# LayerNorm channel-mean reduction of the conformer branch moved from an fp32 ones-matmul to split f32r ones-matmuls, with hi/lo producers on ScalarE and GpSimd

A Trainium2 kernel in raw Bass, reviewed for correctness before it was run.

## The reference

~~~python
import jax, jax.numpy as jnp
from jax import lax
import numpy as np
D_MODEL = 1024
BATCH = 1
SEQ = 512
DEPTH = 2
GROUP_WIDTH = D_MODEL // 4
N_GROUP_HEADS = 4
HEAD_DIM = GROUP_WIDTH // N_GROUP_HEADS
SC_KERNEL = 3
CF_KERNEL = 31
FFN_KERNEL = 3
MOBA_BLOCK = 256
MOBA_TOPK = 3
QUERY_BLOCK = 128
ROPE_THETA = 500000.0
ROPE_DIM = HEAD_DIM // 4
MLA_Q_RANK = 3 * GROUP_WIDTH // 2
MLA_KV_RANK = GROUP_WIDTH // 2
MLA_NOPE_DIM = HEAD_DIM
MLA_ROPE_DIM = HEAD_DIM // 2
MLA_V_DIM = HEAD_DIM
D_FF = ((8 * D_MODEL // 3 + 127) // 128) * 128
EPS = 1e-6
NEG = -1e30
SC_COLS = 3 * GROUP_WIDTH
CF_COLS = 2 * GROUP_WIDTH
MOBA_COLS = 3 * GROUP_WIDTH
MLA_COLS = MLA_Q_RANK + MLA_KV_RANK + MLA_ROPE_DIM
IN_COLS = SC_COLS + CF_COLS + MOBA_COLS + MLA_COLS
SPLITS = (SC_COLS, SC_COLS + CF_COLS, SC_COLS + CF_COLS + MOBA_COLS)
MIX_WIDTH = 4 * GROUP_WIDTH
kernel_name = "hybrid_parallel_conv_moba_mla_block"
def rmsnorm(x, g):
    xf = x.astype(jnp.float32)
    y = xf * lax.rsqrt(jnp.mean(xf * xf, axis=-1, keepdims=True) + EPS)
    return (y * g.astype(jnp.float32)).astype(x.dtype)
def layernorm(x, g, b):
    xf = x.astype(jnp.float32)
    mu = jnp.mean(xf, axis=-1, keepdims=True)
    xc = xf - mu
    y = xc * lax.rsqrt(jnp.mean(xc * xc, axis=-1, keepdims=True) + EPS)
    return (y * g.astype(jnp.float32) + b.astype(jnp.float32)).astype(x.dtype)
def causal_dwconv(x, w):
    k, c = w.shape
    xp = jnp.pad(x, ((0, 0), (k - 1, 0), (0, 0)))
    return lax.conv_general_dilated(xp, w.astype(x.dtype)[:, None, :], (1,), 'VALID',
                                    dimension_numbers=('NWC', 'WIO', 'NWC'),
                                    feature_group_count=c)
def rope_tables(seq, dim):
    inv = 1.0 / (ROPE_THETA ** (jnp.arange(0, dim, 2, dtype=jnp.float32) / dim))
    ang = jnp.arange(seq, dtype=jnp.float32)[:, None] * inv[None, :]
    return jnp.cos(ang), jnp.sin(ang)
def apply_rope(x, cos, sin):
    half = x.shape[-1] // 2
    x1, x2 = x[..., :half], x[..., half:]
    c = cos.astype(x.dtype)
    s = sin.astype(x.dtype)
    return jnp.concatenate([x1 * c - x2 * s, x2 * c + x1 * s], axis=-1)
def merge_chunks(outs):
    nq, b, h, qb, dh = outs.shape
    return jnp.transpose(outs, (1, 0, 3, 2, 4)).reshape(b, nq * qb, h * dh)
def short_conv_mixer(z, w_conv):
    h, b_gate, c_gate = jnp.split(z, 3, axis=-1)
    return b_gate * causal_dwconv(c_gate * h, w_conv)
def conformer_conv_mixer(z, w_conv, b_conv, ln_g, ln_b):
    a, g = jnp.split(z, 2, axis=-1)
    u = a * jax.nn.sigmoid(g)
    u = causal_dwconv(u, w_conv) + b_conv.astype(u.dtype)
    return jax.nn.silu(layernorm(u, ln_g, ln_b))
def moba_attention(z, cos, sin):
    b, s, _ = z.shape
    h, dh = N_GROUP_HEADS, HEAD_DIM
    q, k, v = [t.reshape(b, s, h, dh).transpose(0, 2, 1, 3) for t in jnp.split(z, 3, axis=-1)]
    q = jnp.concatenate([apply_rope(q[..., :ROPE_DIM], cos, sin), q[..., ROPE_DIM:]], axis=-1)
    k = jnp.concatenate([apply_rope(k[..., :ROPE_DIM], cos, sin), k[..., ROPE_DIM:]], axis=-1)
    nb = -(-s // MOBA_BLOCK)
    pad = nb * MOBA_BLOCK - s
    kp = jnp.pad(k, ((0, 0), (0, 0), (0, pad), (0, 0)))
    vp = jnp.pad(v, ((0, 0), (0, 0), (0, pad), (0, 0)))
    kb = kp.reshape(b, h, nb, MOBA_BLOCK, dh)
    vb = vp.reshape(b, h, nb, MOBA_BLOCK, dh)
    kmean = jnp.mean(kb.astype(jnp.float32), axis=3)
    n_sel = min(MOBA_TOPK, nb)
    scale = dh ** -0.5
    bi = jnp.arange(b)[:, None, None, None]
    hi = jnp.arange(h)[None, :, None, None]
    blk_ids = jnp.arange(nb)
    def chunk(c):
        q0 = c * QUERY_BLOCK
        qc = lax.dynamic_slice_in_dim(q, q0, QUERY_BLOCK, axis=2)
        own = q0 // MOBA_BLOCK
        gate = jnp.einsum('bhqd,bhnd->bhqn', qc.astype(jnp.float32), kmean)
        gate = jnp.where(blk_ids < own, gate, -jnp.inf)
        _, idx = lax.top_k(gate, n_sel)
        valid = idx < own
        kg = kb[bi, hi, idx]
        vg = vb[bi, hi, idx]
        s_sel = jnp.einsum('bhqd,bhqnkd->bhqnk', qc, kg).astype(jnp.float32) * scale
        s_sel = jnp.where(valid[..., None], s_sel, NEG)
        k_own = lax.dynamic_slice_in_dim(kp, own * MOBA_BLOCK, MOBA_BLOCK, axis=2)
        v_own = lax.dynamic_slice_in_dim(vp, own * MOBA_BLOCK, MOBA_BLOCK, axis=2)
        s_own = jnp.einsum('bhqd,bhkd->bhqk', qc, k_own).astype(jnp.float32) * scale
        qpos = q0 + jnp.arange(QUERY_BLOCK)
        kpos = own * MOBA_BLOCK + jnp.arange(MOBA_BLOCK)
        s_own = jnp.where(kpos[None, :] <= qpos[:, None], s_own, NEG)
        sc = jnp.concatenate([s_sel.reshape(b, h, QUERY_BLOCK, n_sel * MOBA_BLOCK), s_own], axis=-1)
        p = jax.nn.softmax(sc, axis=-1).astype(v.dtype)
        p_sel = p[..., :n_sel * MOBA_BLOCK].reshape(b, h, QUERY_BLOCK, n_sel, MOBA_BLOCK)
        p_own = p[..., n_sel * MOBA_BLOCK:]
        return (jnp.einsum('bhqnk,bhqnkd->bhqd', p_sel, vg)
                + jnp.einsum('bhqk,bhkd->bhqd', p_own, v_own))
    return merge_chunks(lax.map(chunk, jnp.arange(s // QUERY_BLOCK)))
def mla_attention(z, g_q, g_kv, w_uq, w_ukv, cos, sin):
    b, s, _ = z.shape
    h = N_GROUP_HEADS
    cq, ckv, kr = jnp.split(z, (MLA_Q_RANK, MLA_Q_RANK + MLA_KV_RANK), axis=-1)
    q = (rmsnorm(cq, g_q) @ w_uq).reshape(b, s, h, MLA_NOPE_DIM + MLA_ROPE_DIM).transpose(0, 2, 1, 3)
    q_nope = q[..., :MLA_NOPE_DIM]
    q_rope = apply_rope(q[..., MLA_NOPE_DIM:], cos, sin)
    kv = (rmsnorm(ckv, g_kv) @ w_ukv).reshape(b, s, h, MLA_NOPE_DIM + MLA_V_DIM).transpose(0, 2, 1, 3)
    k_nope = kv[..., :MLA_NOPE_DIM]
    v = kv[..., MLA_NOPE_DIM:]
    k_rope = apply_rope(kr, cos, sin)
    scale = (MLA_NOPE_DIM + MLA_ROPE_DIM) ** -0.5
    kpos = jnp.arange(s)
    def chunk(c):
        q0 = c * QUERY_BLOCK
        qn = lax.dynamic_slice_in_dim(q_nope, q0, QUERY_BLOCK, axis=2)
        qr = lax.dynamic_slice_in_dim(q_rope, q0, QUERY_BLOCK, axis=2)
        sc = (jnp.einsum('bhqd,bhkd->bhqk', qn, k_nope)
              + jnp.einsum('bhqd,bkd->bhqk', qr, k_rope)).astype(jnp.float32) * scale
        qpos = q0 + jnp.arange(QUERY_BLOCK)
        sc = jnp.where(kpos[None, :] <= qpos[:, None], sc, NEG)
        p = jax.nn.softmax(sc, axis=-1).astype(v.dtype)
        return jnp.einsum('bhqk,bhkd->bhqd', p, v)
    return merge_chunks(lax.map(chunk, jnp.arange(s // QUERY_BLOCK)))
def conv_ffn_block(h, w_up, w_conv, w_down):
    u = causal_dwconv(h @ w_up, w_conv)
    g, v = jnp.split(u, 2, axis=-1)
    return (jax.nn.silu(g) * v) @ w_down
def setup_inputs(seed: int = 0) -> dict:
    key = jax.random.key(seed)
    ks = jax.random.split(key, 20)
    f32 = jnp.float32
    def nrm(k, shape, scale):
        return jax.random.normal(k, shape, f32) * scale
    def gain(k, shape):
        return 1.0 + 0.02 * jax.random.normal(k, shape, f32)
    L = DEPTH
    return {
        "x": jax.random.normal(ks[0], (BATCH, SEQ, D_MODEL), f32),
        "norm_mix_pre": gain(ks[1], (L, D_MODEL)),
        "norm_mix_post": gain(ks[2], (L, D_MODEL)),
        "norm_ffn_pre": gain(ks[3], (L, D_MODEL)),
        "norm_ffn_post": gain(ks[4], (L, D_MODEL)),
        "w_in": nrm(ks[5], (L, D_MODEL, IN_COLS), D_MODEL ** -0.5),
        "conv_a": nrm(ks[6], (L, SC_KERNEL, GROUP_WIDTH), SC_KERNEL ** -0.5),
        "conv_b": nrm(ks[7], (L, CF_KERNEL, GROUP_WIDTH), CF_KERNEL ** -0.5),
        "conv_b_bias": nrm(ks[8], (L, GROUP_WIDTH), 0.01),
        "ln_b_gain": gain(ks[9], (L, GROUP_WIDTH)),
        "ln_b_bias": nrm(ks[10], (L, GROUP_WIDTH), 0.01),
        "mla_q_norm": gain(ks[11], (L, MLA_Q_RANK)),
        "mla_kv_norm": gain(ks[12], (L, MLA_KV_RANK)),
        "w_uq": nrm(ks[13], (L, MLA_Q_RANK, N_GROUP_HEADS * (MLA_NOPE_DIM + MLA_ROPE_DIM)), MLA_Q_RANK ** -0.5),
        "w_ukv": nrm(ks[14], (L, MLA_KV_RANK, N_GROUP_HEADS * (MLA_NOPE_DIM + MLA_V_DIM)), MLA_KV_RANK ** -0.5),
        "w_out": nrm(ks[15], (L, MIX_WIDTH, D_MODEL), MIX_WIDTH ** -0.5),
        "w_ffn_up": nrm(ks[16], (L, D_MODEL, 2 * D_FF), D_MODEL ** -0.5),
        "conv_ffn": nrm(ks[17], (L, FFN_KERNEL, 2 * D_FF), FFN_KERNEL ** -0.5),
        "w_ffn_down": nrm(ks[18], (L, D_FF, D_MODEL), D_FF ** -0.5),
    }
def reference(x, norm_mix_pre, norm_mix_post, norm_ffn_pre, norm_ffn_post, w_in,
              conv_a, conv_b, conv_b_bias, ln_b_gain, ln_b_bias, mla_q_norm, mla_kv_norm,
              w_uq, w_ukv, w_out, w_ffn_up, conv_ffn, w_ffn_down):
    seq = x.shape[1]
    cos_c, sin_c = rope_tables(seq, ROPE_DIM)
    cos_d, sin_d = rope_tables(seq, MLA_ROPE_DIM)
    for l in range(DEPTH):
        h = rmsnorm(x, norm_mix_pre[l])
        z = h @ w_in[l]
        z_sc, z_cf, z_moba, z_mla = jnp.split(z, SPLITS, axis=-1)
        y_a = short_conv_mixer(z_sc, conv_a[l])
        y_b = conformer_conv_mixer(z_cf, conv_b[l], conv_b_bias[l], ln_b_gain[l], ln_b_bias[l])
        y_c = moba_attention(z_moba, cos_c, sin_c)
        y_d = mla_attention(z_mla, mla_q_norm[l], mla_kv_norm[l], w_uq[l], w_ukv[l], cos_d, sin_d)
        y = jnp.concatenate([y_a, y_b, y_c, y_d], axis=-1) @ w_out[l]
        x = x + rmsnorm(y, norm_mix_post[l])
        f = conv_ffn_block(rmsnorm(x, norm_ffn_pre[l]), w_ffn_up[l], conv_ffn[l], w_ffn_down[l])
        x = x + rmsnorm(f, norm_ffn_post[l])
    return x
_drawn_inputs = setup_inputs
def setup_inputs(seed=0):
    import zlib
    import numpy as np
    out = dict(_drawn_inputs(seed))
    spreads = {}
    factors = {'norm_ffn_post': 3.274,
     'conv_b_bias': 4.33,
     'ln_b_gain': 10.462,
     'ln_b_bias': 35.045,
     'mla_q_norm': 8.0,
     'mla_kv_norm': 8.0}
    for name, (base, spread) in spreads.items():
        noise = np.random.default_rng([zlib.crc32(name.encode()), seed]).standard_normal(out[name].shape)
        drawn = base * np.exp(spread * noise) if base else spread * noise
        out[name] = __import__('jax').numpy.asarray(drawn.astype(out[name].dtype))
    for name, factor in factors.items():
        out[name] = (out[name] * factor).astype(out[name].dtype)
    return out
~~~

## The kernel before

This version passed the check below.

Parts that the change does not touch are left out, as marked.

~~~python
import concourse.bass as bass
from concourse import mybir
from contextlib import ExitStack
P = 128
T = 512
TC = T // P
D = 1024
KD = D // P
HALF = D // 2
DEPTH = 2
GW = 256
HEADS = 4
DH = 64
MLA_ROPE = 32
MLA_QK = DH + MLA_ROPE
Q_RANK, KV_RANK = 384, 128
D_FF = 2816
NF = D_FF // P
EPS = 1e-6
MASKED = -1e30
MOBA_SCALE = DH ** -0.5
MLA_SCALE = MLA_QK ** -0.5
CF_TAPS, SC_TAPS, FFN_TAPS = 31, 3, 3
# ... lines 24 to 28 left out
SMALL = []
# ... lines 30 to 34 left out
NSMALL = _at
VC = {n: a for n, a, _ in SMALL}
VC["conv_ffn"] = NSMALL
NVEC = NSMALL + FFN_TAPS * 2 * NF
HALFROWS = NVEC // 2
W_IN_COLS = ([CF0 + GW, CF0, CF0 + GW + P, CF0 + P]
# ... lines 41 to 45 left out
U_VAL, VAL_K = 8, (3, 3, 2)
U_CKV, U_CQ = U_VAL + len(VAL_K), U_VAL + len(VAL_K) + 1
VKR = GW + MLA_ROPE
U_UKV, U_UR, U_UQ = 21, 22, 23
U_OUT = 24
U_UP = U_OUT + 2 * KD
U_DOWN = U_UP + 2 * NF
NU = U_DOWN + 2 * NF
RAW, SPLIT = 3, 4
LEAD = 3
LAST_ROWS = 3
GAIN_BANKS, VEC_BANKS = (6, 7), (4, 5)
assert NU % SPLIT == 0
G_CF, G_QK, G_V, G_CKV, G_KR, G_SC = 0, 4, 8, 10, 12, 15
G_CQ = (11, 13, 14)
G_MK, G_MV, G_MR, G_MQ, G_PV = 21, 23, 25, 26, 28
G_UP = 32
NG = G_UP + 2 * NF
STAT, SCORE_BANKS, PT_BANKS = 4, (5, 6, 7, 4), (2, 3)
RING = (0, 1, 2, 3, 5, 6)
CF_BANK = 7
VAL_BANKS = (2, 3, STAT, 5)
LATE_BANKS = {G_CKV: 6, G_CQ[0]: 0, G_KR: 3}
LATENT_BANKS = (3, 0, 1, 2, 3, 0, 1)
PV_BANKS = (0, 1)
UP_BANKS = (4, 5, 6, 7)
MIX, FFN = 0, 1
# ... lines 73 to 88 left out
EVENTS = ["ckv", "cq", "ln"]
SQUARES = dict(ckv=1, cq=3, ln=2)
WIDTH = dict(ckv=KV_RANK, cq=Q_RANK, ln=GW)
NEV = len(EVENTS)
NSQ = sum(SQUARES.values())
NADD = NSQ - NEV
# ... lines 95 to 98 left out
RMS_ORDER = [("y", 0), ("y", 1), ("x", 0), ("x", 1), ("y", 2), ("y", 3), ("x", 2), ("x", 3)]
# ... lines 100 to 105 left out
CF_VECTOR = {3: 2, 4: 1, 5: 1, 6: 1, 7: 1, 8: 4, 9: 4, 10: 4, 11: 2, 12: 4, 13: 4, 14: 3}
CF_SCALAR = {3: 1, **{g: 3 for g in range(4, 14)}}
assert sum(CF_VECTOR.values()) == CF_TAPS and sum(CF_SCALAR.values()) == CF_TAPS
PARTS = ((0, 1), (2,), (3,))
PAIRS = HEADS
STEPS = 2 * len(PARTS)
N_UNIT = PAIRS * STEPS
N_ROW = 2 * HEADS * TC
NPROB = 5
TRAIL = 3
QUERIES_AT = (0, 2)
VALUES_AT = (4, 6, 8)
PV_TAKEN = (4, 8, 12)
ATT_TAIL = TRAIL + 7
OUT_LO, NEXT_AT = (8, 10, 12, 14), (N_UNIT, N_UNIT + 4)
ROPE_AT, ROPE_HI, ROPE_LO = (0, 1), 4, 4
OUT_EARLY = {N_UNIT + 1: 0, N_UNIT + 3: 1}
# ... lines 123 to 130 left out
def hybrid_trunk_kernel(nc, inp, rope_tables, out):
# ... lines 132 to 134 left out
    ALU = mybir.AluOpType
    ACT = mybir.ActivationFunctionType
    def fp(ap):
        return ap.bitcast(f32)
    with ExitStack() as ctx:
        def sem(name):
            return ctx.enter_context(nc.semaphore(name))
# ... lines 142 to 144 left out
            for n in shape[1:]:
                size *= n
            if offset is None:
                offset = at[0]
                at[0] += -(-size // 32) * 32
            return nc.alloc_sbuf_tensor_at(name, shape, dt, offset=offset)
        x = place("x", [P, TC, D], f32)
        xn = place("xn", [P, KD, 2, T], f32r)
        slots_at = at[0]
        hid = place("hid", [P, NF, 2, T], f32r)
        SLOT = 2 * T * 4
        raw = place("raw", [P, RAW, 8 * P], f32)
        wsp = place("wsp", [P, SPLIT, 2, 8 * P], f32r)
        ident = place("ident", [P, P], f32)
        ones = place("ones", [P, P], f32)
        causal = place("causal", [P, P], f32)
        ident_r = place("ident_r", [P, P], f32r)
        causal_r = place("causal_r", [P, P], f32r)
        rope_c = place("rope_c", [P, 2, T], f32)
        rope_d = place("rope_d", [P, 2, T], f32)
        vec_all = place("vec_all", [P, DEPTH, NVEC], f32)
        var = place("var", [P, TC], f32)
        rstd = place("rstd", [P, TC], f32)
        ln_var = place("ln_var", [P, TC], f32)
        ln_rstd = place("ln_rstd", [P, TC], f32)
        power = place("power", [P, TC], f32)
        ssq = place("ssq", [P, 16], f32)
        rms_v = place("rms_v", [P, 16], f32)
        half_ssq = place("half_ssq", [P, 2], f32)
        rms_r = place("rms_r", [P, 16], f32)
        negmax = place("negmax", [P, N_ROW], f32)
        rowsum = place("rowsum", [P, N_ROW], f32)
        rowinv = place("rowinv", [P, N_ROW], f32)
        tmp_at = at[0]
        cf_out = place("cf_out", [P, 2, T], f32, tmp_at)
        sc_u = place("sc_u", [P, T + 2], f32, tmp_at + 4096)
        sq = place("sq", [P, 2, T], f32, tmp_at + 10240)
# ... lines 182 to 189 left out
        Y_SLOT = dict(a=0, b=2, c=4, d=6)
        QM, KM, VM, VL, CQN, CKVN, PT = 8, 10, 12, 14, 16, 19, 16
        def slot(n):
            return slots_at + n * SLOT
        def by_head(first):
            return hid[:, first:first + 2, :, :].rearrange("p a b t -> p (a b t)")\
                .rearrange("p (n s d) -> p n s d", n=TC * HEADS, s=2)
        vm, vl = by_head(VM), by_head(VL)
        def values_of(tile, half, s):
            return tile[:, 2 * half * HEADS:2 * (half + 1) * HEADS, s, :].rearrange("p (c h) d -> p c h d", c=2)
        pt_early = hid[:, PT:PT + 2, :, :].rearrange("p a b t -> p (a b t)")[:, 0:12 * P]\
            .rearrange("p (n s t) -> p n s t", n=2, s=2)
        pt_late = hid[:, PT + 2:PT + 6, :, :].rearrange("p a b t -> p (a b t)")\
# ... lines 203 to 228 left out
        ps = ctx.enter_context(nc.psum_tensor("ps", [P, 8, T], f32))
        EV_BANK = dict(ckv=STAT, cq=STAT, ln=CF_BANK)
        EV_SQ = dict(ckv=sq, cq=sq, ln=ln_sq)
        EV_VAR = dict(ckv=var, cq=var, ln=ln_var)
        EV_RSTD = dict(ckv=rstd, cq=rstd, ln=ln_rstd)
# ... lines 234 to 257 left out
        xl_done = sem("xl_done")
        group_done = sem("group_done")
        row_done = sem("row_done")
        y_done = sem("y_done")
        y_half = sem("y_half")
        x_half = sem("x_half")
        v_step = sem("v_step")
        sq_done = sem("sq_done")
        add_done = sem("add_done")
        stat_done = sem("stat_done")
        var_done = sem("var_done")
        rstd_done = sem("rstd_done")
        spread_done = sem("spread_done")
        cf_tanh = sem("cf_tanh")
        glu_done = sem("glu_done")
        cf_prod = sem("cf_prod")
        cf_sum = sem("cf_sum")
        cf_conv = sem("cf_conv")
        mean_done = sem("mean_done")
        cf_cent = sem("cf_cent")
        cf_norm = sem("cf_norm")
        cf_affine = sem("cf_affine")
        cf_swish = sem("cf_swish")
        cf_val = sem("cf_val")
        sc_gate = sem("sc_gate")
        sc_prod = sem("sc_prod")
        sc_val = sem("sc_val")
        y_hi = sem("y_hi")
        y_ready = sem("y_ready")
        qk_taken = sem("qk_taken")
        rot_done = sem("rot_done")
        rot_sin = sem("rot_sin")
        rot_hi = sem("rot_hi")
        qk_ready = sem("qk_ready")
        vm_hi = sem("vm_hi")
        vm_ready = sem("vm_ready")
        vl_hi = sem("vl_hi")
# ... lines 295 to 366 left out
        ROWS = 2 * (KD - 1) + 2 * (NF - 1)
# ... lines 368 to 386 left out
        def split_hi(act, l, u):
# ... lines 388 to 393 left out
            if l * NU + u >= SPLIT:
                s, count = released(*divmod(l * NU + u - SPLIT, NU))
                act.wait_ge(s, count)
            act.activation(wsp[:, u % SPLIT, 0, 0:nk * n], raw[:, r, 0:nk * n], ACT.Copy).then_inc(hi_done, 1)
        def split_lo(eng, l, u):
            l, u = l + u // NU, u % NU
# ... lines 400 to 403 left out
            eng.tensor_tensor(wsp[:, u % SPLIT, 1, 0:nk * n], raw[:, (l * NU + u) % RAW, 0:nk * n],
                              fp(wsp[:, u % SPLIT, 0, 0:nk * n]), ALU.subtract).then_inc(lo_done, 1)
        def col(l, name, c=0):
            a = VC[name] + c
# ... lines 408 to 421 left out
        def _(sp):
# ... lines 423 to 425 left out
            def load(l, u):
# ... lines 427 to 430 left out
                dst = raw[:, r, 0:nk * n].rearrange("p (k n) -> p k n", n=n)
                sp.dma_start(dst, src).then_inc(raw_in[r], 16)
            def load_gain(stage, i, name, l):
                sp.dma_start(gains[stage][:, i, :], inp[name][l, :].partition_broadcast(P)).then_inc(gain_in, 16)
            def place_heads(l):
                sp.wait_ge(group_done, l * NG + G_MK)
                sp.wait_ge(kr_lo, l + 1)
                for h in (1, 3):
                    sp.dma_start(fp(ml_k[h][DH:MLA_QK, :, :]), fp(kr[DH:MLA_QK, :, :])).then_inc(kr_placed, 16)
                sp.wait_ge(kn_ready, l * 2 + 2)
                for h in (1, 3):
                    sp.dma_start(fp(ml_k[h][0:DH, :, :]), fp(ml_k[h - 1][DH:P, :, :])).then_inc(keys_moved, 16)
                sp.wait_ge(qn_ready, l * 2 + 2)
                for h in (1, 3):
                    sp.dma_start(fp(ml_q[h][0:DH, :, :]), fp(ml_q[h - 1][DH:P, :, :])).then_inc(queries_moved, 16)
                sp.wait_ge(keys_moved, (l + 1) * 32)
                for h in (0, 2):
                    sp.dma_start(fp(ml_k[h][DH:MLA_QK, :, :]), fp(kr[DH:MLA_QK, :, :])).then_inc(kr_placed, 16)
                sp.wait_ge(rope_ready, l + 1)
                sp.wait_ge(queries_moved, (l + 1) * 32)
                for h in range(HEADS):
                    r0 = MLA_ROPE * h
                    sp.dma_start(fp(ml_q[h][DH:MLA_QK, :, :]), fp(ml_rope[r0:r0 + MLA_ROPE, :, :])).then_inc(rope_placed, 16)
            load_x(0)
            load_x(1)
# ... lines 456 to 490 left out
        def _(pe):
            def product(dst, a, b, start, stop):
                pe.matmul(dst, a[0], b[0], start=start, stop=False, skip_group_check=True)
                pe.matmul(dst, a[0], b[1], start=False, stop=False, skip_group_check=True)
# ... lines 495 to 661 left out
            for l in range(DEPTH):
                first_groups(l, 2 * l, FFN, 0, 0)
                for g in range(4, G_MK):
# ... lines 665 to 671 left out
                            for c, bank in chunks:
                                for k in range(k0, min(k0 + 3, KD)):
                                    xk = [xn[:, k, s, c * P:(c + 1) * P] for s in range(2)]
                                    last = product(ps[:, bank, 0:VKR], xk, (w[:, 0, k - k0, :], w[:, 1, k - k0, :]),
                                                   k == 0, k == KD - 1)
                    elif g == G_KR:
                        bank_taken_over(l, g)
                        pe.wait_ge(kr_copied, l * 2 + 2)
                        for c in range(TC):
                            last = pe.transpose(ps[0:MLA_QK, bank_of(g), c * P:(c + 1) * P], kr_tok[:, c, :], ident[:, :])
                    else:
                        bank_taken_over(l, g)
                        u = g + 1 if g in (G_CKV, G_CQ[0]) else g
                        weights_ready(l, u)
                        if g == 17:
                            dense(g, bank_of(g), x_pairs, ks=range(1))
                            spread("ckv", l)
                            dense(g, bank_of(g), x_pairs, ks=range(1, 4))
                            pe.wait_ge(cf_conv, l + 1)
                            pe.wait_ge(cf_sum, (l + 1) * (CF_TAPS - 1))
                            for c in range(2):
                                last = pe.matmul(ps[:, CF_BANK, :], ones[:, :], cf_out[:, c, :], start=c == 0, stop=c == 1)
                            last.then_inc(mean_done, 1)
                            last = dense(g, bank_of(g), x_pairs, ks=range(4, KD))
                        elif g == 18:
                            dense(g, bank_of(g), x_pairs, ks=range(3))
                            stat("cq", l)
                            dense(g, bank_of(g), x_pairs, ks=range(3, 6))
                            stat("ln", l)
                            last = dense(g, bank_of(g), x_pairs, ks=range(6, KD))
                        else:
                            last = dense(u, bank_of(g), x_pairs)
                    last.then_inc(group_done, 1)
                    if g == 14:
                        stat("ckv", l)
                    if g == 18:
                        spread("cq", l)
                        spread("ln", l)
                pe.wait_ge(lat_ready, l * 4 + 1)
                weights_ready(l, U_UKV)
                for i in range(2):
                    g = G_MK + i
                    bank_taken_over(l, g)
                    dense(U_UKV, bank_of(g), [pair(hid[:, CKVN])], c0=i * P).then_inc(group_done, 1)
                wkv = weights(U_UKV)
                for half in range(2):
                    g = G_MV + half
                    bank_taken_over(l, g)
                    for j in range(2):
                        c = 2 * half + j
                        last = product(ps[:, bank_of(g), j * GW:(j + 1) * GW],
                                       [hid[:, CKVN, s, c * P:(c + 1) * P] for s in range(2)],
                                       [wkv[:, s, 0, GW:2 * GW] for s in range(2)], True, True)
                    last.then_inc(group_done, 1)
                pe.wait_ge(lat_ready, l * 4 + 4)
                latents = [pair(hid[:, CQN + j]) for j in range(3)]
                weights_ready(l, U_UR)
                bank_taken_over(l, G_MR)
# ... lines 730 to 735 left out
                PRODUCTS = ((0, 0), (0, 1), (1, 0))
# ... lines 737 to 826 left out
                if l == 0:
                    pe.wait_ge(mask_set, 2)
                for t in range(N_UNIT + ATT_TAIL):
                    if t < N_UNIT and t % 2 == 0:
# ... lines 831 to 863 left out
                        elif k == NF - LAST_ROWS:
                            last_rows(l, U_DOWN + NF, NF, FFN)
                        if half == 1 and l + 1 < DEPTH and k in (13, 16):
                            transposes_x(2 * l + 2, FFN, (k - 13) // 3)
        @block.gpsimd
        def _(pool):
            pool.memset(ident[:, :], 0.0).then_inc(ident_set, 1)
            pool.memset(causal[:, :], 0.0).then_inc(ident_set, 1)
            pool.memset(ones[:, :], 1.0).then_inc(ident_set, 1)
            pool.wait_ge(ident_set, 3)
            pool.affine_select(out=ident[:, :], in_=ident[:, :], compare_op=ALU.not_equal, fill=1.0, base=0,
                               pattern=[[-1, P]], channel_multiplier=1).then_inc(ident_set, 1)
            pool.affine_select(out=causal[:, :], in_=causal[:, :], compare_op=ALU.is_ge, fill=MASKED,
                               base=0, pattern=[[-1, P]], channel_multiplier=1).then_inc(ident_set, 1)
            pool.memset(power[:, :], -0.5).then_inc(ident_set, 1)
            pool.wait_ge(ident_set, 6)
            def sums(ev, l):
                for k in range(1, SQUARES[ev]):
                    pool.wait_ge(sq_done, l * NSQ + squares_before(ev) + k + 1)
                    if k > 1:
                        pool.wait_ge(add_done, l * NADD + adds_before(ev) + k - 1)
                    tile = EV_SQ[ev]
                    pool.tensor_tensor(tile[:, 0, :], tile[:, 0, :], tile[:, 1, :], ALU.add).then_inc(add_done, 1)
            def rsqrt(ev, l):
                pool.wait_ge(var_done, l * NEV + EVENTS.index(ev) + 1)
                pool.tensor_tensor(EV_RSTD[ev][:, :], EV_VAR[ev][:, :], power[:, :], ALU.pow).then_inc(rstd_done, 1)
            def token_rsqrt(n):
                i = n % 16
                pool.wait_ge(rms_var, n + 1)
                pool.tensor_tensor(rms_r[:, i:i + 1], rms_v[:, i:i + 1], power[:, 0:1], ALU.pow).then_inc(rms_rstd, 1)
            for c in range(TC):
                token_rsqrt(rms_no(-1, FFN, "x", c))
                if c == 1:
                    for half in range(2):
                        cols = slice(half * HALF, (half + 1) * HALF)
                        pool.wait_ge((w0_hi, hi_done)[half], 1)
                        pool.tensor_tensor(wsp[:, 0, 1, cols], raw[:, 0, cols], fp(wsp[:, 0, 0, cols]), ALU.subtract)\
                            .then_inc((w0_lo, lo_done)[half], 1)
            for l in range(DEPTH):
                for j in range(1, CF_TAPS):
                    pool.wait_ge(cf_prod, l * CF_TAPS + j + 1)
                    if j > 1:
                        pool.wait_ge(cf_sum, l * (CF_TAPS - 1) + j - 1)
                    pool.tensor_tensor(cf_out[:, 1, :], cf_out[:, 1, :], cf_tmp[:, j % 2, :], ALU.add)\
                        .then_inc(cf_sum, 1)
                rsqrt("ckv", l)
                sums("cq", l)
                sums("ln", l)
                rsqrt("cq", l)
                rsqrt("ln", l)
                def out_lo(i, cols):
                    u = U_OUT + i
                    pool.wait_ge(hi_done, l * NU + u + 1)
                    return pool.tensor_tensor(wsp[:, u % SPLIT, 1, cols], raw[:, (l * NU + u) % RAW, cols],
                                              fp(wsp[:, u % SPLIT, 0, cols]), ALU.subtract)
                pool.wait_ge(lo_done, l * NU + U_OUT)
                out_lo(0, slice(0, D)).then_inc(lo_done, 1)
                def values_lo(pair):
                    dst = hid[:, Y_SLOT["c"] + pair]
                    pool.wait_ge(pv_hi, l * PAIRS + pair + 1)
                    pool.tensor_tensor(dst[:, 1, :], pv_sums[pair][:, :], fp(dst[:, 0, :]), ALU.subtract).then_inc(pv_ready, 1)
                for t in range(N_UNIT):
                    pool.wait_ge(inv_done, l * N_UNIT + t + 1)
                    for cols, row in chunks_of(t):
# ... lines 928 to 937 left out
                    if t == ROPE_LO:
                        pool.wait_ge(rot_hi, l * 5 + 5)
                        pool.tensor_tensor(ml_rope[:, 1, :], ml_rot[:, :], fp(ml_rope[:, 0, :]), ALU.subtract)\
                            .then_inc(rope_ready, 1)
                    pair, r = divmod(t - 1 - TRAIL - PV_TAKEN[2], STEPS)
# ... lines 943 to 960 left out
        def _(dve):
# ... lines 962 to 1027 left out
            def start_lo(c, q):
                dve.wait_ge(xh_done, 2 * c + q + 1)
                dve.tensor_tensor(xn_at(c, q, 1), xt_at(FFN, c, q), fp(xn_at(c, q, 0)), ALU.subtract).then_inc(xl_done, 1)
            token_var(start(0))
            dve.wait_ge(gain_spread, 1)
# ... lines 1033 to 1059 left out
            for l in range(DEPTH):
# ... lines 1061 to 1072 left out
                def rot_lo(n):
                    dve.wait_ge(rot_hi, l * 5 + n + 1)
                    dst, e = hid[:, (QM, KM, QM + 1, KM + 1)[n]], rot[:, n % 2, :]
                    dve.scalar_tensor_tensor(dst[:, 1, :], e, MOBA_SCALE if n % 2 else 1.0, fp(dst[:, 0, :]),
                                             ALU.mult, ALU.subtract).then_inc(qk_ready, 1)
                def group_a_lo(c):
                    dve.wait_ge(y_hi, l * 4 + 3 * c + 1)
                    dst = hid[:, Y_SLOT["a"] + c]
                    dve.tensor_tensor(dst[:, 1, :], sc_w[:, :], fp(dst[:, 0, :]), ALU.subtract).then_inc(y_ready, 1)
                cf_j = 0
                for g in range(G_MK):
# ... lines 1084 to 1087 left out
                    if G_V < g <= G_V + 2:
                        i = g - 1 - G_V
                        dve.wait_ge(vm_hi, l * 2 + i + 1)
                        dve.tensor_tensor(values_of(vm, i, 1), heads_at(val_at(i, 0, GW)), fp(values_of(vm, i, 0)),
                                          ALU.subtract).then_inc(vm_ready, 1)
                    if g == G_KR + 2:
                        dve.wait_ge(kr_hi, l + 1)
                        dve.scalar_tensor_tensor(kr[DH:MLA_QK, 1, :], rot[DH:MLA_QK, 0, :], MLA_SCALE,
                                                 fp(kr[DH:MLA_QK, 0, :]), ALU.mult, ALU.subtract).then_inc(kr_lo, 1)
                    if g in (14, 18):
                        event_var("ckv" if g == 14 else "cq", l)
# ... lines 1099 to 1101 left out
                    if g == 18:
                        dve.wait_ge(lat_hi, l * 4 + 1)
                        dst = hid[:, CKVN]
                        dve.scalar_tensor_tensor(dst[:, 1, :], lat[:, 3, :], col(l, "mla_kv_norm"), fp(dst[:, 0, :]),
                                                 ALU.mult, ALU.subtract).then_inc(lat_ready, 1)
                    if g == 17:
                        dve.wait_ge(mean_done, l + 1)
# ... lines 1109 to 1128 left out
                    if g == 20:
                        for j in range(3):
                            dve.wait_ge(lat_hi, l * 4 + j + 2)
                            dst = hid[:, CQN + j]
                            dve.scalar_tensor_tensor(dst[:, 1, :], lat[:, j, :], col(l, "mla_q_norm", j),
                                                     fp(dst[:, 0, :]), ALU.mult, ALU.subtract).then_inc(lat_ready, 1)
                        for c in range(2):
                            dve.wait_ge(y_hi, l * 4 + c + 2)
                            dst = hid[:, Y_SLOT["b"] + c]
                            dve.scalar_tensor_tensor(dst[:, 1, :], cf_out[:, c, :], 0.5, fp(dst[:, 0, :]),
                                                     ALU.mult, ALU.subtract).then_inc(y_ready, 1)
                    if g in (1, 3):
                        c = g // 2
# ... lines 1142 to 1183 left out
                    for _ in range(CF_VECTOR.get(g, 0)):
# ... lines 1185 to 1194 left out
                        else:
                            st.wait()
                            dve.scalar_tensor_tensor(cf_out[:, 0, :], cf_u[:, 0, j:j + T], col(l, "conv_b", 2 * j),
                                                     ps[:, CF_BANK, :], ALU.mult, ALU.add).then_inc(cf_conv, 1)
                for i in range(2):
                    dve.wait_ge(kn_hi, l * 2 + i + 1)
                    dve.scalar_tensor_tensor(ml_k[2 * i][:, 1, :], ps[:, bank_of(G_MK + i), :], MLA_SCALE,
                                             fp(ml_k[2 * i][:, 0, :]), ALU.mult, ALU.subtract).then_inc(kn_ready, 1)
                for half in range(2):
                    if half:
# ... lines 1205 to 1207 left out
                    dve.tensor_tensor(values_of(vl, half, 1),
                                      heads_at(ps[:, bank_of(G_MV + half), :].rearrange("p (c d) -> p c d", c=2)),
                                      fp(values_of(vl, half, 0)), ALU.subtract).then_inc(vl_ready, 1)
                def query_lo(i):
                    dve.wait_ge(qn_hi, l * 2 + i + 1)
                    dve.tensor_tensor(ml_q[2 * i][:, 1, :], ps[:, bank_of(G_MQ + i), :], fp(ml_q[2 * i][:, 0, :]),
                                      ALU.subtract).then_inc(qn_ready, 1)
                def head_sum(pair, i, late):
                    cols = slice(i * 2 * P, (i + 1) * 2 * P)
# ... lines 1217 to 1226 left out
                for t in range(N_UNIT + ATT_TAIL):
                    if t % 2 == 0 and t + 1 < N_UNIT:
                        maximum(t + 1)
                    if TRAIL <= t < N_UNIT + TRAIL:
                        s = t - TRAIL
                        dve.wait_ge(pt_hi, l * N_UNIT + s + 1)
                        src = ps[:, PT_BANKS[s % 2], 0:blocks_of(s) * P].rearrange("p (k t) -> p k t", t=P)
                        dve.tensor_tensor(pt_of(s, 1), src, fp(pt_of(s, 0)), ALU.subtract).then_inc(pt_ready, 1)
                    if t % 2 and t + 1 < N_UNIT:
                        maximum(t + 1)
# ... lines 1237 to 1378 left out
        def _(act):
# ... lines 1380 to 1397 left out
            def normed_hi(l, stage, c):
                n = norm_no(l, stage)
                for q in range(2):
                    act.wait_ge(xt_done, (n * TC + c) * 2 + q + 1)
                    act.activation(xn_at(c, q, 0), xt_at(stage, c, q), ACT.Copy).then_inc(xh_done, 1)
            def square(ev, k, src, l):
                if k == 0:
# ... lines 1405 to 1414 left out
            def start_hi(c, q):
                act.wait_ge(xt_done, 2 * c + q + 1)
                act.activation(xn_at(c, q, 0), xt_at(FFN, c, q), ACT.Copy).then_inc(xh_done, 1)
            def first_hi(half):
                cols = slice(half * HALF, (half + 1) * HALF)
                act.wait_ge(raw_in[0], 16)
                act.activation(wsp[:, 0, 0, cols], raw[:, 0, cols], ACT.Copy).then_inc((w0_hi, hi_done)[half], 1)
            start_hi(0, 0)
            first_hi(0)
            start_hi(0, 1)
            start_hi(1, 0)
            first_hi(1)
            start_hi(1, 1)
            split_hi(act, 0, 1)
            act.wait_ge(x_in[2], 16)
            square_x(rms_no(-1, FFN, "x", 2), 2)
            act.wait_ge(x_in[3], 16)
            square_x(rms_no(-1, FFN, "x", 3), 3)
            split_hi(act, 0, 2)
            split_hi(act, 0, 3)
            normed_hi(-1, FFN, 2)
            normed_hi(-1, FFN, 3)
            act.wait_ge(ident_set, 6)
            act.activation(ident_r[:, :], ident[:, :], ACT.Copy).then_inc(mask_set, 1)
            act.activation(causal_r[:, :], causal[:, :], ACT.Copy).then_inc(mask_set, 1)
            for l in range(DEPTH):
                act.wait_ge(vec_set, l + 1)
                def rot_hi_part(n):
                    act.wait_ge(rot_done, l * 5 + n + 1)
                    if n < 4:
                        dst, e = hid[:, (QM, KM, QM + 1, KM + 1)[n]], rot[:, n % 2, :]
                    else:
                        dst, e = ml_rope, ml_rot[:, :]
                    act.activation(dst[:, 0, :], e, ACT.Copy, scale=MOBA_SCALE if n in (1, 3) else 1.0).then_inc(rot_hi, 1)
                def group_a_hi(c):
                    act.wait_ge(sc_val, l * 2 + c + 1)
                    act.activation(hid[:, Y_SLOT["a"] + c, 0, :], sc_w[:, :], ACT.Copy).then_inc(y_hi, 1)
                def latent(j, g):
                    group_ready(g, l)
                    act.activation(lat[:, j, :], ps[:, bank_of(g), :], ACT.Copy).then_inc(lat_in, 1)
                cf_j = 0
                for g in range(G_MK):
                    if g >= 1:
                        split_hi(act, l, g + LEAD)
                    if g in (0, 2):
                        c = g // 2
                        group_ready(g, l)
                        act.activation(rot[:, c, :], ps[:, bank_of(g), :], ACT.Tanh, scale=0.5).then_inc(cf_tanh, 1)
                    if G_QK < g <= G_V:
                        rot_hi_part(g - 1 - G_QK)
                    if G_V < g <= G_V + 2:
                        i = g - 1 - G_V
                        group_ready(g - 1, l)
                        act.activation(kr_tok[:, 2 * i:2 * i + 2, :], val_at(i, VKR - MLA_QK, VKR), ACT.Copy)\
                           .then_inc(kr_copied, 1)
                        act.activation(values_of(vm, i, 0), heads_at(val_at(i, 0, GW)), ACT.Copy).then_inc(vm_hi, 1)
                    for _ in range(CF_SCALAR.get(g, 0)):
                        j, cf_j = cf_j, cf_j + 1
                        if j == 0:
                            act.wait_ge(glu_done, l * 2 + 2)
                            act.activation(cf_out[:, 1, :], cf_u[:, 1, 0:T], ACT.Identity, scale=col(l, "conv_b", 1),
                                           bias=col(l, "conv_b_bias", 1)).then_inc(cf_prod, 1)
                            continue
                        if j > 2:
                            act.wait_ge(cf_sum, l * (CF_TAPS - 1) + j - 2)
                        act.activation(cf_tmp[:, j % 2, :], cf_u[:, 1, j:j + T], ACT.Copy,
                                       scale=col(l, "conv_b", 2 * j + 1)).then_inc(cf_prod, 1)
                    if g == G_KR + 1:
                        act.wait_ge(kr_done, l + 1)
                        act.activation(kr[DH:MLA_QK, 0, :], rot[DH:MLA_QK, 0, :], ACT.Copy, scale=MLA_SCALE).then_inc(kr_hi, 1)
                    if g == 11:
                        latent(3, G_CKV)
                    if g - 1 in G_CQ:
                        latent(G_CQ.index(g - 1), g - 1)
                    if g == 12:
                        act.wait_ge(lat_in, l * 4 + 1)
                        square("ckv", 0, lat[:, 3, :], l)
                    if g == 17:
                        act.wait_ge(lat_norm, l * 4 + 1)
                        act.activation(hid[:, CKVN, 0, :], lat[:, 3, :], ACT.Copy, scale=col(l, "mla_kv_norm"))\
                           .then_inc(lat_hi, 1)
                    if g == 16:
                        act.wait_ge(lat_in, l * 4 + 4)
                        for j in range(3):
                            square("cq", j, lat[:, j, :], l)
                    if g == 17:
                        for c in range(2):
                            act.wait_ge(cf_cent, l * 2 + c + 1)
                            square("ln", c, cf_out[:, c, :], l)
                        group_a_hi(0)
                    if g == 19:
                        for c in range(2):
                            act.wait_ge(cf_norm, l * 2 + c + 1)
                            act.activation(cf_out[:, c, :], cf_out[:, c, :], ACT.Identity,
                                           scale=col(l, "ln_b_gain", c), bias=col(l, "ln_b_bias", c))\
                               .then_inc(cf_affine, 1)
                            act.wait_ge(cf_affine, l * 2 + c + 1)
                            act.activation(cf_th[:, c, :], cf_out[:, c, :], ACT.Tanh, scale=0.5).then_inc(cf_swish, 1)
                    if g == 20:
                        for j in range(3):
                            act.wait_ge(lat_norm, l * 4 + j + 2)
                            act.activation(hid[:, CQN + j, 0, :], lat[:, j, :], ACT.Copy,
                                           scale=col(l, "mla_q_norm", j)).then_inc(lat_hi, 1)
                        for c in range(2):
                            act.wait_ge(cf_val, l * 2 + c + 1)
                            act.activation(hid[:, Y_SLOT["b"] + c, 0, :], cf_out[:, c, :], ACT.Copy, scale=0.5)\
                               .then_inc(y_hi, 1)
                    if g >= G_SC and (g - G_SC) % 3 == 0:
# ... lines 1523 to 1525 left out
                        group_ready(g, l)
                        act.activation(sc_w[:, :], ps[:, bank_of(g), :], ACT.Copy).then_inc(sc_gate, 1)
                split_hi(act, l, U_OUT)
                for i in range(2):
                    group_ready(G_MK + i, l)
                    act.activation(ml_k[2 * i][:, 0, :], ps[:, bank_of(G_MK + i), :], ACT.Copy, scale=MLA_SCALE)\
                        .then_inc(kn_hi, 1)
                group_a_hi(1)
                for half in range(2):
                    group_ready(G_MV + half, l)
                    act.activation(values_of(vl, half, 0),
                                   heads_at(ps[:, bank_of(G_MV + half), :].rearrange("p (c d) -> p c d", c=2)),
                                   ACT.Copy).then_inc(vl_hi, 1)
                split_hi(act, l, U_OUT + 1)
                for t in range(N_UNIT + ATT_TAIL):
                    if TRAIL <= t < N_UNIT + TRAIL:
# ... lines 1542 to 1550 left out
                        act.activation(pt_of(s, 0), ps[:, PT_BANKS[s % 2], 0:blocks_of(s) * P]
                                       .rearrange("p (k t) -> p k t", t=P), ACT.Copy).then_inc(pt_hi, 1)
                    if t < N_UNIT:
                        if t >= NPROB:
# ... lines 1555 to 1564 left out
                    if t - 1 in QUERIES_AT:
                        i = QUERIES_AT.index(t - 1)
                        group_ready(G_MQ + i, l)
                        act.activation(ml_q[2 * i][:, 0, :], ps[:, bank_of(G_MQ + i), :], ACT.Copy).then_inc(qn_hi, 1)
                    if t == ROPE_HI:
                        rot_hi_part(4)
                    if t in NEXT_AT:
                        split_hi(act, l, U_OUT + LEAD + NEXT_AT.index(t))
                    for pair in range(PAIRS):
# ... lines 1574 to 1584 left out
                        if rel == PV_TAKEN[2]:
                            act.wait_ge(pv_sum, (l * PAIRS + pair) * 2 + 2)
                            act.activation(hid[:, y, 0, :], pv_sums[pair][:, :], ACT.Copy).then_inc(pv_hi, 1)
                for n in range(len(NEXT_AT), KD):
                    split_hi(act, l, U_OUT + n + LEAD)
# ... lines 1590 to 1616 left out
                def hidden_hi(p):
                    act.wait_ge(f_done, l * NF + p + 1)
                    act.activation(hid[:, p, 0, :], c_v[:, :], ACT.Copy).then_inc(f_hi, 1)
                for p in range(NF):
                    if p:
# ... lines 1622 to 1663 left out
_WEIGHTS = ["x", "w_in", "w_uq", "w_ukv", "w_out", "w_ffn_up", "w_ffn_down",
            "norm_mix_pre", "norm_mix_post", "norm_ffn_pre", "norm_ffn_post"]
ROPE_THETA = 500000.0
# ... lines 1667 to 1677 left out
def kernel(**inputs):
# ... lines 1679 to 1683 left out
    def dram(name, a):
        arrays[name] = a
        return nc.dram_tensor(name, a.shape, mybir.dt.from_np(a.dtype), kind="ExternalInput").ap()
# ... lines 1687 to 1699 left out
    out = nc.dram_tensor("out_x", (1, T, D), mybir.dt.float32, kind="ExternalOutput").ap()
# ... lines 1701 to 1704 left out
~~~

## The change

The column sum that gives the LayerNorm mean used two fp32 matmuls of `ones` against `cf_out`. The new version splits each half of `cf_out` into an f32r high part (ScalarE, `conv_hi`) and low part (GpSimd, `conv_lo`). Both go into the group-b slots of `hid`, which only receive their final contents at g == 20. TensorE then accumulates four f32r matmuls against `ones_r`, taking channel half 1 first so that each half can start as soon as its own convolution and split are done.

~~~diff
--- before.py
+++ after.py
@@ -159,8 +159,9 @@
         ones = place("ones", [P, P], f32)
         causal = place("causal", [P, P], f32)
         ident_r = place("ident_r", [P, P], f32r)
         causal_r = place("causal_r", [P, P], f32r)
+        ones_r = place("ones_r", [P, P], f32r)
         rope_c = place("rope_c", [P, 2, T], f32)
         rope_d = place("rope_d", [P, 2, T], f32)
         vec_all = place("vec_all", [P, DEPTH, NVEC], f32)
         var = place("var", [P, TC], f32)
@@ -272,8 +273,10 @@
         glu_done = sem("glu_done")
         cf_prod = sem("cf_prod")
         cf_sum = sem("cf_sum")
         cf_conv = sem("cf_conv")
+        mean_hi = [sem(f"mean_hi{c}") for c in range(2)]
+        mean_lo = [sem(f"mean_lo{c}") for c in range(2)]
         mean_done = sem("mean_done")
         cf_cent = sem("cf_cent")
         cf_norm = sem("cf_norm")
         cf_affine = sem("cf_affine")
@@ -686,12 +689,17 @@
                         if g == 17:
                             dense(g, bank_of(g), x_pairs, ks=range(1))
                             spread("ckv", l)
                             dense(g, bank_of(g), x_pairs, ks=range(1, 4))
-                            pe.wait_ge(cf_conv, l + 1)
-                            pe.wait_ge(cf_sum, (l + 1) * (CF_TAPS - 1))
-                            for c in range(2):
-                                last = pe.matmul(ps[:, CF_BANK, :], ones[:, :], cf_out[:, c, :], start=c == 0, stop=c == 1)
+                            if l == 0:
+                                pe.wait_ge(mask_set, 3)
+                            for c in (1, 0):
+                                pe.wait_ge(mean_hi[c], l + 1)
+                                for s in range(2):
+                                    if s:
+                                        pe.wait_ge(mean_lo[c], l + 1)
+                                    last = pe.matmul(ps[:, CF_BANK, :], ones_r[:, :], hid[:, Y_SLOT["b"] + c, s, :],
+                                                     start=c == 1 and s == 0, stop=c == 0 and s == 1)
                             last.then_inc(mean_done, 1)
                             last = dense(g, bank_of(g), x_pairs, ks=range(4, KD))
                         elif g == 18:
                             dense(g, bank_of(g), x_pairs, ks=range(3))
@@ -878,13 +886,19 @@
             pool.memset(power[:, :], -0.5).then_inc(ident_set, 1)
             pool.wait_ge(ident_set, 6)
             def sums(ev, l):
                 for k in range(1, SQUARES[ev]):
+                    if ev == "cq" and k == 2:
+                        conv_lo(0, l)
                     pool.wait_ge(sq_done, l * NSQ + squares_before(ev) + k + 1)
                     if k > 1:
                         pool.wait_ge(add_done, l * NADD + adds_before(ev) + k - 1)
                     tile = EV_SQ[ev]
                     pool.tensor_tensor(tile[:, 0, :], tile[:, 0, :], tile[:, 1, :], ALU.add).then_inc(add_done, 1)
+            def conv_lo(c, l):
+                dst = hid[:, Y_SLOT["b"] + c]
+                pool.wait_ge(mean_hi[c], l + 1)
+                pool.tensor_tensor(dst[:, 1, :], cf_out[:, c, :], fp(dst[:, 0, :]), ALU.subtract).then_inc(mean_lo[c], 1)
             def rsqrt(ev, l):
                 pool.wait_ge(var_done, l * NEV + EVENTS.index(ev) + 1)
                 pool.tensor_tensor(EV_RSTD[ev][:, :], EV_VAR[ev][:, :], power[:, :], ALU.pow).then_inc(rstd_done, 1)
             def token_rsqrt(n):
@@ -905,8 +919,9 @@
                     if j > 1:
                         pool.wait_ge(cf_sum, l * (CF_TAPS - 1) + j - 1)
                     pool.tensor_tensor(cf_out[:, 1, :], cf_out[:, 1, :], cf_tmp[:, j % 2, :], ALU.add)\
                         .then_inc(cf_sum, 1)
+                conv_lo(1, l)
                 rsqrt("ckv", l)
                 sums("cq", l)
                 sums("ln", l)
                 rsqrt("cq", l)
@@ -1436,8 +1451,9 @@
             normed_hi(-1, FFN, 3)
             act.wait_ge(ident_set, 6)
             act.activation(ident_r[:, :], ident[:, :], ACT.Copy).then_inc(mask_set, 1)
             act.activation(causal_r[:, :], causal[:, :], ACT.Copy).then_inc(mask_set, 1)
+            act.activation(ones_r[:, :], ones[:, :], ACT.Copy).then_inc(mask_set, 1)
             for l in range(DEPTH):
                 act.wait_ge(vec_set, l + 1)
                 def rot_hi_part(n):
                     act.wait_ge(rot_done, l * 5 + n + 1)
@@ -1448,8 +1464,14 @@
                     act.activation(dst[:, 0, :], e, ACT.Copy, scale=MOBA_SCALE if n in (1, 3) else 1.0).then_inc(rot_hi, 1)
                 def group_a_hi(c):
                     act.wait_ge(sc_val, l * 2 + c + 1)
                     act.activation(hid[:, Y_SLOT["a"] + c, 0, :], sc_w[:, :], ACT.Copy).then_inc(y_hi, 1)
+                def conv_hi(c):
+                    if c:
+                        act.wait_ge(cf_sum, (l + 1) * (CF_TAPS - 1))
+                    else:
+                        act.wait_ge(cf_conv, l + 1)
+                    act.activation(hid[:, Y_SLOT["b"] + c, 0, :], cf_out[:, c, :], ACT.Copy).then_inc(mean_hi[c], 1)
                 def latent(j, g):
                     group_ready(g, l)
                     act.activation(lat[:, j, :], ps[:, bank_of(g), :], ACT.Copy).then_inc(lat_in, 1)
                 cf_j = 0
@@ -1492,11 +1514,15 @@
                     if g == 17:
                         act.wait_ge(lat_norm, l * 4 + 1)
                         act.activation(hid[:, CKVN, 0, :], lat[:, 3, :], ACT.Copy, scale=col(l, "mla_kv_norm"))\
                            .then_inc(lat_hi, 1)
+                    if g == 15:
+                        conv_hi(1)
                     if g == 16:
                         act.wait_ge(lat_in, l * 4 + 4)
                         for j in range(3):
+                            if j == 2:
+                                conv_hi(0)
                             square("cq", j, lat[:, j, :], l)
                     if g == 17:
                         for c in range(2):
                             act.wait_ge(cf_cent, l * 2 + c + 1)
~~~

## The check

The check is the build for the chip, then a run in the instruction-level simulator with its race detector on. The run must end, and the outputs must be finite and agree with the reference within bounds. The ways it can end:

A. it passes
B. a data race: two accesses to the same memory (SBUF, PSUM or DRAM) that nothing orders, a PSUM bank conflict among them
C. a semaphore race: a wait that different increments can meet, or an increment or clear that is not ordered with a wait and can change what the wait sees
D. deadlock or hang: instructions wait on each other for ever, whether the build finds the cycle, the simulator stops, or the run times out
E. NaN or inf turns up in an output or on the way
F. wrong values: finite, but they differ from the reference by more than the check allows
G. a read of memory that was never written or still holds another tile's data, or an access out of bounds
H. the build refuses the kernel: no space, an operand or instruction that the hardware rules do not allow, or a check of the builder such as low-precision accumulation
I. the chip stops the program with an error

## The review, before the run

**1. PSUM bank `CF_BANK` (least trusted).** This bank has another user before the mean.
- VectorE accumulates the taps of channel half 0 there. Its last tap reads it: `dve.scalar_tensor_tensor(cf_out[:, 0, :], ..., ps[:, CF_BANK, :], ...).then_inc(cf_conv, 1)`.
- TensorE then overwrites the bank with the mean.

The old code put `pe.wait_ge(cf_conv, l + 1)` ahead of both matmuls, which also protected the bank. The new loop is `for c in (1, 0)`. Its first matmul, with `start=c == 1 and s == 0`, writes all of `ps[:, CF_BANK, :]` after only `mean_hi[1]`. `conv_hi(1)` waits for `cf_sum` alone, and that chain runs ScalarE products to GpSimd sums. Only `conv_hi(0)` waits for `cf_conv`, and TensorE meets `mean_hi[0]` two matmuls too late.

Some other wait might order them. `CF_VECTOR` places 28 taps at g ≤ 13 and the last 3 at g == 14, at the end of VectorE's iteration.
- `spread("ckv", l)` needs `rstd_done`, which needs `var_done` from `event_var` at VectorE's g == 14. That call is coded before that iteration's taps.
- `weights_ready(l, 17)` needs the low half of unit 17. If VectorE splits unit g + `LEAD` as ScalarE does, that is also iteration 14, before the taps. The call is in omitted lines; a lag of one iteration would close the gap.
- The `RING` bank for g = 17 is apparently 6, last used by `G_CKV` and drained by ScalarE's `latent(3, G_CKV)`.
- `mean_lo[1]` comes from GpSimd after `mean_hi[1]`, with no VectorE link.
- `mask_set` comes from ScalarE.

None of these covers taps 28 to 30. TensorE's write and VectorE's reads and writes of one bank are unordered, in both layers. The Trainium skill's PSUM page says that such an overlap on one bank and quadrant is a collision, not an arbitrated stall.

**2. `hid[:, Y_SLOT["b"] + c]` (slots 2 and 3).** ScalarE writes plane 0 and GpSimd plane 1. TensorE reads them behind `mean_hi[c]` and `mean_lo[c]`. The rewrite at g == 20 waits for `cf_val`, which descends from `mean_done`. In layer 1 the FFN readers of layer 0 precede `group_done` of the new layer, so that reuse is ordered. Scratch tiles overlaid on slots 2 and 3 by omitted `place` lines are a smaller doubt.

**3. `cf_out`.** `conv_hi(1)` waits for all 30 `cf_sum` increments per layer. `conv_hi(0)` waits for `cf_conv`. GpSimd's reads follow `mean_hi`. VectorE's centring waits for `mean_done`, after both readers. Safe.

**4. Semaphore counts.** Each of the four new semaphores gets one increment per layer against `l + 1`. `mask_set` now reaches 3, all from ScalarE in order, so the later wait for 2 still holds.

**5. Deadlock.** GpSimd runs `conv_lo(1)` before `rsqrt("ckv")`. It needs only ScalarE's g == 15, which precedes ScalarE's `lat_norm` wait at 17. `conv_lo(0)` sits before the third cq square's sum. ScalarE issues `conv_hi(0)` after squares 0 and 1, and it needs only VectorE's g == 14. No cycle.

**6. Space.** `ones_r` adds 512 bytes. The visible tiles put `tmp_at` near 198,048, and `sq` ends near 212,384. The skill's SBUF page gives about 208 KiB (212,992) usable. Tight, but the visible tiles fit.

**7. Numerics and operands.** Ones are exact in f32r, and hi plus lo keeps nearly the fp32 value. One start, one stop, 512 columns in one bank. `conv_lo` is defined before `sums` is called. `ones_r` is written before `mask_set` reaches 3.

Chances: A 18%, B 70%, C 2%, D 2%, E 1%, F 3%, G 1%, H 3%, I 0%.

Forecast: B

## The result

The version failed with a data race.

~~~text
PsumBankConflict: PSUM bank conflict (core 0): PE WRITE(ps) and the earlier DVE READ(ps) both use PSUM bank 7, partitions 0-31, and nothing orders them: the earlier instruction is DVE instruction #104 and engine PE is only synchronized with DVE instructions through #101. Two engines may not access one 2048-byte PSUM bank within the same 32-partition quadrant at the same time, reads included and whether or not their bytes overlap (here partitions 0-127 on DVE and 0-127 on PE): the bank is one single-ported RAM per partition and the hardware does not arbitrate. On trn2 the NEFF runs to completion and NRT reports TRAINIUM_NC_ERROR_TYPE_PSUM_COLLISION (NRT_EXEC_COMPLETED_WITH_ERR, code 1004), a colliding read can return corrupted data and a colliding Activation or DVE write is mostly dropped; measured for every pairing of a PE write, an Activation read or write and a DVE read or write in one block, clean across quadrants and across banks. Order the two with a semaphore wait, or put them on different banks. (neuron-cc's scheduler fences such pairs, in a pass concourse does not run; Tile serializes the accesses to each PSUM bank.)
Prior Instruction I-7979 : DVE TensorScalarPtr wait:S[v_step]>=38 out=[dt.float32@cf_out_75_set:[[1024, 128], [1, 512]]] in=[dt.float32@cf_u_85_set+30:[[1084, 128], [1, 512]], dt.float32@vec_all_62_set+66:[[420, 128], [1, 1]], dt.float32@ps_set+3584:[[4096, 128], [1, 512]]] op0=AluOpType.mult reverse0=False op1=AluOpType.add reverse1=False apply_transpose=False is_tensor_scalar_addr=False is_scalar_tensor_tensor=True is_tensor_tensor_scan=False negate_second_output=False  update:S[cf_conv]++1
Current Instruction I-1346 :  PE Matmult wait:S[mean_hi1]>=1 out=[dt.float32@ps_set+3584:[[4096, 128], [1, 512]]] in=[dt.float32r@hid_51_set+3072:[[22528, 128], [1, 512]], dt.float32r@ones_r_59_set:[[128, 128], [1, 128]]] start_tensor_calc=True stop_tensor_calc=False tile_size=(128, 128) tile_position=(0, 0) 
~~~

## The repair

A later version passed the same check. Against the failing version:

~~~diff
--- before.py
+++ after.py
@@ -686,18 +686,19 @@
                         bank_taken_over(l, g)
                         u = g + 1 if g in (G_CKV, G_CQ[0]) else g
                         weights_ready(l, u)
                         if g == 17:
                             dense(g, bank_of(g), x_pairs, ks=range(1))
                             spread("ckv", l)
                             dense(g, bank_of(g), x_pairs, ks=range(1, 4))
                             if l == 0:
                                 pe.wait_ge(mask_set, 3)
+                            pe.wait_ge(cf_conv, l + 1)
                             for c in (1, 0):
                                 pe.wait_ge(mean_hi[c], l + 1)
                                 for s in range(2):
                                     if s:
                                         pe.wait_ge(mean_lo[c], l + 1)
                                     last = pe.matmul(ps[:, CF_BANK, :], ones_r[:, :], hid[:, Y_SLOT["b"] + c, s, :],
                                                      start=c == 1 and s == 0, stop=c == 0 and s == 1)
                             last.then_inc(mean_done, 1)
                             last = dense(g, bank_of(g), x_pairs, ks=range(4, KD))
~~~

## Why

**What was lost.** PSUM bank 7 (`CF_BANK = 7`) has two users in turn. VectorE keeps the running convolution of channel half 0 there. TensorE then writes the channel mean over it.

The old code put `pe.wait_ge(cf_conv, l + 1)` ahead of both mean matmuls. That wait did two jobs. It said that `cf_out[:, 0, :]` was ready, and it said that VectorE had finished with the bank.

The change moved the first job to ScalarE, where `conv_hi(0)` now waits for `cf_conv`, and dropped the second. The loop `for c in (1, 0)` starts with half 1. Its first matmul writes all of `ps[:, CF_BANK, :]` after `pe.wait_ge(mean_hi[c], l + 1)` with c = 1. `conv_hi(1)` waits only for `cf_sum`, which counts GpSimd's additions for half 1. TensorE meets `mean_hi[0]`, the semaphore that descends from `cf_conv`, only before the third matmul.

**How the message comes about.**
- The current instruction reads `hid_51_set+3072`. Slot `Y_SLOT["b"] + 1` is 3, and 3 × 2 × 512 = 3072, so this is c = 1, s = 0. It waits for `S[mean_hi1]>=1`, which is l = 0, and has `start_tensor_calc=True`.
- Its output `ps_set+3584` is 7 × 512, the start of bank 7.
- The prior instruction reads the same `ps_set+3584` and `cf_u_85_set+30`, which is j = 30, the last tap. It updates `cf_conv`.

TensorE is "only synchronized with DVE instructions through #101", and the last tap is #104. The gap of three agrees with `CF_VECTOR`, which puts three taps (28 to 30) at g == 14, if each tap is one instruction; the message names only the last.

Program order explains why the wait behind `spread("ckv", l)` does not help; the other waits partly rest on lines left out. `event_var("ckv", l)` at g == 14 is coded before that iteration's taps. So the chain through `spread("ckv", l)` reaches VectorE only up to that point.

**The repair.** It adds one line, `pe.wait_ge(cf_conv, l + 1)`, before the `for c in (1, 0)` loop. The increment sits on the last tap itself, the last VectorE access to the bank before the mean. That tap also waits on `v_step` (`S[v_step]>=38`), apparently the chain of earlier taps, whose lines are left out. One wait therefore covers all of VectorE's use of the bank, in each layer.

This is a real cure and not a silenced check: it restores the ordering edge that the older version had. Nothing else in the repair changes. The splits, `ones_r`, the four new semaphores and the order of the halves stay as they were, and the version passed, so none of them was the fault on its own. The price is that half 1's matmuls no longer start before half 0's convolution is complete, although its split can still run early.

Putting the mean in another bank might have kept the early start, if one is free at that point (`RING`, `STAT` and `CF_BANK` together name all eight); this was not run.

**Not settled.** The message proves missing order, not that wrong numbers came out. The checker stopped in layer 0; layer 1 has the same code, but its race was not run. Which wait gave TensorE its view up to #101 is not shown.

## On a chip

Yes, it could do harm. By the Trainium skill's page "PSUM — Partial Sum Buffer" and the tool message, two engines that overlap on one bank and quadrant collide without arbitration: the run ends with status 1004, reads can return wrong data and VectorE writes are mostly dropped. By the code, even without an exact overlap, a mean matmul that lands before the last tap replaces the partial sum that the tap reads; whether the timing brings this about was not run.

## The review in hindsight

The review named the cause and the letter. The deciding step was to treat the removed `pe.wait_ge(cf_conv, l + 1)` as a guard of the bank as well as of the data: it "also protected the bank". It then asked what the first write of the bank waits for, and found that `conv_hi(1)` "waits for `cf_sum` alone".

It also went through five other possible routes from VectorE to TensorE before concluding. It found that `event_var` is coded before the three taps at g == 14. The tool's gap from #101 to #104 agrees with its "None of these covers taps 28 to 30".

One of those routes, `weights_ready(l, 17)`, rested on omitted lines. The review said so, and said what would have closed the gap. The places it called safe stayed unchanged in the version that passed.

## What to carry to other kernels

When a change moves or splits a wait, list everything the old wait ordered: the data it announced, and also the memory its consumer overwrites. If an accumulation is reordered so that another operand comes first, and the bank's previous user is another engine, the instruction with `start` has to come after a wait for that user. Follow each remaining wait back to the exact instruction that increments its semaphore, since a chain that ends three instructions short of the last access does not order it. For PSUM, do this by bank and quadrant and count reads too.
